# A change to a kernel

A Trainium2 kernel in Tile. Each change is traced through the code before it is run; then its result is given, and at the end why.

## The inputs

From the reference program:

~~~python
D_MODEL = 2048
BATCH = 1
SEQ = 512
DEPTH = 2
DEC_BATCH = 8
DEC_SEQ = 16
PAST_LEN = 512
CHUNK = 64
Q_BLOCK = 128
N_MIXERS = 2
N_SB_LAYERS = (DEPTH + 1) // 2
N_GLA_LAYERS = DEPTH // 2
SB_HEADS = 16
SB_HEAD_DIM = D_MODEL // SB_HEADS
SB_WIDTH = SB_HEADS * SB_HEAD_DIM
GLA_HEADS = 4
GLA_DK = (D_MODEL // 2) // GLA_HEADS
GLA_DV = D_MODEL // GLA_HEADS
GLA_GATE_RANK = 16
GLA_TAU = 16.0
GLA_IN = 2 * GLA_HEADS * GLA_DK + 2 * GLA_HEADS * GLA_DV + GLA_GATE_RANK
EPS = 1e-6
kernel_name = "sb_gla_hybrid_stream_step"
_drawn_inputs = setup_inputs
def setup_inputs(seed: int = 0) -> dict:
    key = jax.random.key(seed)
    ks = jax.random.split(key, 18)
    nrm = lambda k, shape, s: jax.random.normal(k, shape, jnp.float32) * s
    D = D_MODEL
    return {
        "x_prompt": nrm(ks[0], (BATCH, SEQ, D), 1.0),
        "x_sample": nrm(ks[1], (DEC_BATCH, DEC_SEQ, D), 1.0),
        "cache_sb_k": nrm(ks[2], (N_SB_LAYERS, DEC_BATCH, PAST_LEN, SB_HEADS, SB_HEAD_DIM), 1.0),
        "cache_sb_v": nrm(ks[3], (N_SB_LAYERS, DEC_BATCH, PAST_LEN, SB_HEADS, SB_HEAD_DIM), 1.0),
        "state_gla": nrm(ks[4], (N_GLA_LAYERS, DEC_BATCH, GLA_HEADS, GLA_DK, GLA_DV), 1.0),
        "c_prompt": nrm(ks[5], (BATCH, D), 1.0),
        "c_sample": nrm(ks[6], (DEC_BATCH, D), 1.0),
        "w_ada": nrm(ks[7], (DEPTH, D, 3 * D), 0.5 * D ** -0.5),
        "b_ada": nrm(ks[8], (DEPTH, 3 * D), 0.01),
        "norm_g": 1.0 + nrm(ks[9], (DEPTH, D), 0.01),
        "sb_w_in": nrm(ks[10], (N_SB_LAYERS, D, 4 * SB_WIDTH), D ** -0.5),
        "sb_w_out": nrm(ks[11], (N_SB_LAYERS, SB_WIDTH, D), SB_WIDTH ** -0.5),
        "gla_w_in": nrm(ks[12], (N_GLA_LAYERS, D, GLA_IN), D ** -0.5),
        "gla_w_a2": nrm(ks[13], (N_GLA_LAYERS, GLA_GATE_RANK, GLA_HEADS * GLA_DK), GLA_GATE_RANK ** -0.5),
        "gla_b_a": nrm(ks[14], (N_GLA_LAYERS, GLA_HEADS * GLA_DK), 0.1),
        "gla_norm_g": 1.0 + nrm(ks[15], (N_GLA_LAYERS, GLA_HEADS * GLA_DV), 0.01),
        "gla_w_out": nrm(ks[16], (N_GLA_LAYERS, GLA_HEADS * GLA_DV, D), (GLA_HEADS * GLA_DV) ** -0.5),
        "final_norm_g": 1.0 + nrm(ks[17], (D,), 0.01),
    }
def setup_inputs(seed=0):
    import zlib
    import numpy as np
    out = dict(_drawn_inputs(seed))
    spreads = {}
    factors = {'norm_g': 4.673, 'gla_norm_g': 51.159, 'final_norm_g': 31.798, 'gla_b_a': 3.318}
    for name, (base, spread) in spreads.items():
        noise = np.random.default_rng([zlib.crc32(name.encode()), seed]).standard_normal(out[name].shape)
        drawn = base * np.exp(spread * noise) if base else spread * noise
        out[name] = __import__('jax').numpy.asarray(drawn.astype(out[name].dtype))
    for name, factor in factors.items():
        out[name] = (out[name] * factor).astype(out[name].dtype)
    return out
~~~

## The kernel

This version passes the check below. Parts that the changes do not touch are left out, as marked.

~~~python
from contextlib import ExitStack
import concourse.bass as bass
import concourse.tile as tile
from concourse import mybir
from concourse.masks import make_identity
from concourse._compat import with_exitstack
F32 = mybir.dt.float32
F32R = mybir.dt.float32r
U32 = mybir.dt.uint32
BF16 = mybir.dt.bfloat16
AF = mybir.ActivationFunctionType
ALU = mybir.AluOpType
P = 128
D = 2048
KT = D // P
NP = 512
NB = 8
NT = 16
T = NP + NB * NT
NSEQ = NB + 1
HALF = T // 2
PAST = 512
HEADS = 16
GH = 4
NK = 1024
EPS = 1e-6
NEG = -1.0e30
ZSCALE = 128 ** -0.5
TOK = T // P
WR = 4
NKEEP = 5
@with_exitstack
def hybrid_step_kernel(ctx: ExitStack, tc: tile.TileContext, A: dict, O: list):
    nc = tc.nc
    PS = bass.MemoryType.PSUM
    y_p, y_s, kp_o, vp_o, ks_o, vs_o, sp_o, ss_o = O
    mm = nc.tensor.matmul
    act = nc.scalar.activation
    dve = nc.vector
    def load(out, in_):
        nc.sync.dma_start(out=out, in_=in_)
    def store(out, in_):
        nc.sync.dma_start(out=out, in_=in_)
    cp = ctx.enter_context(tc.tile_pool(name="cp", bufs=1))
    hp = ctx.enter_context(tc.tile_pool(name="hp", bufs=1))
    wp = ctx.enter_context(tc.tile_pool(name="wp", bufs=3))
    ps = ctx.enter_context(tc.tile_pool(name="ps", bufs=1, space=PS))
    dp = ctx.enter_context(tc.tile_pool(name="dp", bufs=1, space=bass.MemoryType.DRAM))
    def bank(tag):
        bufs = {"mm": 5, "z": 1, "tp": 2}[tag]
        return ps.tile([P, 512], F32, tag=tag, name=f"ps_{tag}", bufs=bufs)
    ident = cp.tile([P, P], F32, name="ident")
    make_identity(nc, ident)
    mask_p = cp.tile([P, P], F32, name="mask_p")
    nc.gpsimd.memset(mask_p, 0.0)
    nc.gpsimd.affine_select(out=mask_p, in_=mask_p, pattern=[[-1, P]], base=0,
                            channel_multiplier=1, compare_op=ALU.is_gt, fill=NEG)
    mask_n = cp.tile([P, 32], F32, name="mask_n")
# ... lines 59 to 69 left out
    zero_c = cp.tile([P, 1], F32, name="zero_c")
    nc.gpsimd.memset(zero_c, 0.0)
    mhalf = cp.tile([P, TOK], F32, name="mhalf")
    nc.gpsimd.memset(mhalf, -0.5)
    crow = cp.tile([120, P], F32, name="crow")
    load(crow[0:32, :], A["norm_g"].rearrange("l (k d) -> (l k) d", d=P))
    load(crow[32:48, :], A["gla_norm_g"].rearrange("l (k d) -> (l k) d", d=P))
    load(crow[48:56, :], A["gla_b_a"].rearrange("l (k d) -> (l k) d", d=P))
    load(crow[56:120, :], A["b_ada"][:, :2 * D].rearrange("l (k d) -> l k d", d=P))
    cols = cp.tile([P, 120], F32, name="cols")
    sh_t = [cp.tile([P, KT, NSEQ], F32, name=f"sh{i}") for i in range(2)]
    sc_t = [cp.tile([P, KT, NSEQ], F32, name=f"sc{i}") for i in range(2)]
    gate_d = [dp.tile([NSEQ, D], F32, name=f"gate{i}") for i in range(2)]
    hs = [slice(0, HALF), slice(HALF, T)]
    st_d = {n: [[dp.tile([P, w], F32, name=f"{n}_{h}_{d}") for d in range(2)] for h in range(GH)]
            for n, w in (("k", 256), ("v", 512))}
    x1_d = [dp.tile([P, D], F32, name=f"x1_{a}") for a in range(TOK)]
    og_d = [[dp.tile([P, T], F32, name=f"og{l}_{k}") for k in range(KT)] for l in range(2)]
    def wpiece(src, a, n, pool=wp, bufs=2):
        r = wp.tile([P, 1024], F32, tag="wr", name="wr", bufs=WR)[:, :a * n]
        h, lo = (pool.tile([P, 1024], F32R, tag=t, name=t, bufs=bufs)[:, :a * n] for t in ("wh", "wl"))
        load(r.rearrange("p (a n) -> p a n", a=a), src)
        nc.scalar.copy(h, r)
        dve.tensor_tensor(lo, r, h.bitcast(F32), op=ALU.subtract)
        v = "p (a n) -> p a n"
        return h.rearrange(v, a=a), lo.rearrange(v, a=a)
    def ada_mod(pool, wpool, wtag, wbufs, i, k0, n):
        w, each = 64 * n, 4 // n
        acc = bank("mm")
        src = A["w_ada"][i].rearrange("(p kt) (t n) -> p kt t n", kt=KT, t=3)
        for kt in range(0, KT, each):
            r = wpool.tile([P, 1024], F32, tag=wtag, name=wtag, bufs=wbufs)
            for e in range(each):
                load(r[:, 4 * w * e:4 * w * e + 4 * w].rearrange("p (t n) -> p t n", t=2),
                     src[:, kt + e, 0:2, P * k0:P * k0 + 2 * w])
            r4 = r.rearrange("p (e q c) -> p e q c", e=each, q=4)
            for e in range(each):
                for q in range(4):
                    mm(acc[32 * q:32 * q + 32, :w], cT[:, kt + e, :], r4[:, e, q, :],
                       start=kt + e == 0, stop=kt + e == KT - 1)
            if kt + each < KT:
                yield
        row = pool.tile([P, 256], F32, tag="ada_r", name="ada_r", bufs=2)[:, :w]
        dve.tensor_copy(row, acc[:, :w])
        tp = bank("tp")
        ns = n // 2
        for s in range(ns):
            nc.tensor.transpose(tp[:, P * s:P * s + P], row[:, P * s:P * s + P], ident)
        v = tp[:, :P * ns].rearrange("p (s t h r) -> p t h s r", s=ns, t=2, h=2)
        for h in range(2):
            ks = slice(k0 + ns * h, k0 + ns * h + ns)
            def col(c0):
                return cols[:, c0 + ks.start:c0 + ks.stop].unsqueeze(2).to_broadcast([P, ns, NSEQ])
            sh, sc, b0 = sh_t[i][:, ks, :], sc_t[i][:, ks, :], 56 + 32 * i
            dve.tensor_tensor(sh, v[:, 0, h, :, :NSEQ], col(b0), op=ALU.add)
            dve.scalar_tensor_tensor(sc, v[:, 1, h, :, :NSEQ], 1.0, col(b0 + KT), op0=ALU.add, op1=ALU.add)
            dve.tensor_tensor(sc, sc, col(16 * i), op=ALU.mult)
        yield
    def ada_gate(pool, i):
        bias = pool.tile([P, 512], F32, tag="ada_bg", name="ada_bg")
# ... lines 130 to 134 left out
        for kt in range(KT):
            for hf in range(2):
                r = wp.tile([P, 1024], F32, tag="wr", name="wr", bufs=WR)
# ... lines 138 to 150 left out
    def rstd_of(pool, ss, n, name):
        w = ss.shape[1]
        ms = pool.tile([P, w], F32, tag=name + "_ms", name=name + "_ms")
        nc.gpsimd.tensor_scalar(ms, ss, 1.0 / n, EPS, op0=ALU.mult, op1=ALU.add)
        r = pool.tile([P, w], F32, tag=name + "_r", name=name + "_r")
        nc.gpsimd.tensor_tensor(r, ms, mhalf[:, :w], op=ALU.pow)
        return r
    def rstd_row(pool, ss, bc, a):
        r = rstd_of(pool, ss, D, "nrm")
        wide = pool.tile([P, P], F32, tag="rstd_w", name="rstd_w", bufs=2)
        dve.tensor_copy(wide, r.to_broadcast([P, P]))
        tp = bank("tp")
        mm(tp[:, :P], wide, ident, start=True, stop=True)
        nc.scalar.copy(bc[:, P * a:P * a + P], tp[:, :P])
    def modulate(pool, i, kt, xT, bc):
        h = hp.tile([P, T], F32R, tag=f"hh{kt}", name=f"hh{kt}")
        t = pool.tile([P, T], F32, tag="mod", name="mod", bufs=3)
# ... lines 168 to 174 left out
        lo = hp.tile([P, T], F32R, tag=f"hl{kt}", name=f"hl{kt}")
        act(h[:, :NP], t[:, :NP], AF.Identity, bias=b0)
        nc.scalar.copy(h[:, NP:], t[:, NP:])
        dve.scalar_tensor_tensor(lo[:, :NP], t[:, :NP], b0, h[:, :NP].bitcast(F32),
                                 op0=ALU.add, op1=ALU.subtract)
        dve.tensor_tensor(lo[:, NP:], t[:, NP:], h[:, NP:].bitcast(F32), op=ALU.subtract)
        return h, lo
    def x_src(a):
        if a < 4:
            return A["x_prompt"][0, P * a:P * a + P, :]
        return A["x_sample"].rearrange("b t d -> (b t) d")
    FULL = [(4 * n, 4) for n in range(4)]
    fill, rate = iter(()), 1
    def more():
        for _ in range(rate):
            next(fill, None)
    def ws_gemm(hT, w, n0, evac, segs=FULL):
        acc = [[bank("mm") for _ in hs] for _ in range(2)]
        src = w.rearrange("(kt p) n -> p kt n", p=P)
        k_first, k_last = segs[0][0], segs[-1][0] + segs[-1][1] - 1
        for k0, nk in segs:
            wh, wl = wpiece(src[:, k0:k0 + nk, n0:n0 + 256], nk, 256)
            for half in range(2):
                c = slice(P * half, P * half + P)
                for k4 in range(nk):
                    kt = k0 + k4
                    h, lo = hT[kt]
                    for l, r, last in ((wh, h, False), (wh, lo, False), (wl, h, True)):
                        for nt, s in enumerate(hs):
                            mm(acc[half][nt][:, :HALF], l[:, k4, c], r[:, s],
                               start=kt == k_first and l is wh and r is h,
                               stop=kt == k_last and last)
                if k0 == segs[-1][0]:
                    for nt in range(2):
                        evac(half, nt, acc[half][nt][:, :HALF])
            more()
    def hs_gemm256(hT, w, n0, evac, segs=FULL):
        acc = [bank("mm") for _ in range(3)]
        src = w.rearrange("(kt p) n -> p kt n", p=P)
        k_first, k_last = segs[0][0], segs[-1][0] + segs[-1][1] - 1
        for k0, nk in segs:
            wh, wl = wpiece(src[:, k0:k0 + nk, n0:n0 + 256], nk, 256)
            for g in range(3):
                for a in range(2 * g, min(2 * g + 2, TOK)):
                    o = acc[g][:, 256 * (a % 2):256 * (a % 2) + 256]
                    c = slice(P * a, P * a + P)
                    for k4 in range(nk):
                        kt = k0 + k4
                        h, lo = hT[kt]
                        for l, r, first, last in ((h, wh, True, False), (h, wl, False, False), (lo, wh, False, True)):
                            mm(o, l[:, c], r[:, k4, :], start=kt == k_first and first and a % 2 == 0,
                               stop=kt == k_last and last, skip_group_check=True)
                if k0 == segs[-1][0]:
                    for a in range(2 * g, min(2 * g + 2, TOK)):
                        evac(a, acc[g][:, 256 * (a % 2):256 * (a % 2) + 256])
            more()
    def hs_gemm512(hT, w, n0, evac, mid=None, toks=range(TOK), piece=wpiece):
        acc = {a: bank("mm") for a in toks}
        src = w.rearrange("(kt p) n -> p kt n", p=P)
        for pc in range(8):
            if pc == 2 and mid is not None:
                mid()
            for k2 in range(2):
                hT[2 * pc + k2]
            wh, wl = piece(src[:, 2 * pc:2 * pc + 2, n0:n0 + 512], 2, 512)
            for a in toks:
                c = slice(P * a, P * a + P)
                for k2 in range(2):
                    kt = 2 * pc + k2
                    h, lo = hT[kt]
                    for l, r, first, last in ((h, wh, True, False), (h, wl, False, False), (lo, wh, False, True)):
                        mm(acc[a], l[:, c], r[:, k2, :], start=kt == 0 and first, stop=kt == KT - 1 and last)
                if pc == 7:
                    evac(a, acc[a])
            more()
    class Branch(dict):
        def __init__(self, layer):
            self.layer, self.on_chip = layer, {}
        def __missing__(self, kt):
            r = self.on_chip.get(kt)
            if r is None:
                r = wp.tile([P, 1024], F32, tag="wr", name="og_in", bufs=WR)[:, :T]
                load(r, og_d[self.layer][kt])
            h = hp.tile([P, T], F32R, tag=f"hh{kt}", name=f"hh{kt}")
            lo = hp.tile([P, T], F32R, tag=f"hl{kt}", name=f"hl{kt}")
            nc.scalar.copy(h, r)
            dve.tensor_tensor(lo, r, h.bitcast(F32), op=ALU.subtract)
            self[kt] = h, lo
            return self[kt]
    def abreast(units, n):
        going = []
        while units or going:
            while units and len(going) < n:
                going.append(units.pop(0))
            going = [u for u in going if next(u, u) is not u]
    def gate_bc(pool, i, c):
        g = pool.tile([P, 2, 512], F32, tag="gate_bc", name="gate_bc", bufs=2)
        cs = slice(512 * c, 512 * c + 512)
        load(g[:, 0, :], gate_d[i][0, cs].partition_broadcast(P))
        for b in range(NB):
            load(g[NT * b:NT * b + NT, 1, :], gate_d[i][1 + b, cs].partition_broadcast(NT))
        return g
    l0 = ExitStack()
    ad = l0.enter_context(tc.tile_pool(name="ad", bufs=1, reuse_waits="tile"))
    qp = l0.enter_context(tc.tile_pool(name="qp", bufs=2, reuse_waits="tile"))
    cT = ad.tile([P, KT, 32], F32, name="cT")
    nc.gpsimd.memset(cT, 0.0)
    def put(dst, eng, part):
        def evac(half, nt, pt):
            o = dst[:, half, hs[nt]]
            if part:
                dve.tensor_tensor(o, pt, o, op=ALU.add)
            else:
                eng(o, pt)
        return evac
    def put_rows(dst, part):
        def evac(a, pt):
            if part:
                dve.tensor_tensor(dst[:, a, :], pt, dst[:, a, :], op=ALU.add)
            else:
                nc.scalar.copy(dst[:, a, :], pt)
        return evac
    def silu_times(o, z):
        sg = qp.tile([P, HALF], F32, tag="sg", name="sg")
        act(sg, z, AF.Sigmoid)
        dve.tensor_tensor(sg, z, sg, op=ALU.mult)
        dve.tensor_tensor(o, o, sg, op=ALU.mult)
    def put_silu(o):
        def evac(half, nt, pt):
            silu_times(o[:, half, hs[nt]], pt)
        return evac
    def head_tiles():
        q, k = (qp.tile([P, 2, T], F32, tag=n, name=n) for n in ("q", "k"))
        return q, k, qp.tile([P, TOK, 256], F32, tag="v", name="v")
    def project(t, p, segs, part, values=True):
        q, k, v = t
        w, n0, end = A["sb_w_in"][0], 256 * p, segs[-1] == FULL[-1]
        ws_gemm(h1, w, n0 + D, put(k, dve.tensor_copy, part), segs)
        ws_gemm(h1, w, n0, put(q, nc.scalar.copy, part), segs)
        if end:
            key_rows(k, n0)
        if values:
            project_values(v, p, segs, part)
    def project_values(v, p, segs, part):
        w, n0, end = A["sb_w_in"][0], 256 * p, segs[-1] == FULL[-1]
        hs_gemm256(h1, w, n0 + 2 * D, put_rows(v, part), segs)
        if end:
            store(vp_rows[:, n0:n0 + 256].rearrange("(a p) n -> p a n", p=P), v[:, :4, :])
            store(vs_rows[:, n0:n0 + 256], v[:, 4, :])
    kp_rows = kp_o.rearrange("l b t h d -> (l b t) (h d)")
    vp_rows = vp_o.rearrange("l b t h d -> (l b t) (h d)")
    ks_rows = ks_o.rearrange("l b t h d -> (l b t) (h d)")
    vs_rows = vs_o.rearrange("l b t h d -> (l b t) (h d)")
    def key_rows(k, n0):
        kr = qp.tile([P, TOK, 256], F32, tag="kr", name="kr", bufs=1)
        for g in range(3):
            tp = bank("tp")
            toks = range(2 * g, min(2 * g + 2, TOK))
            for a in toks:
                for hh in range(2):
                    c = 256 * (a % 2) + P * hh
                    nc.tensor.transpose(tp[:, c:c + P], k[:, hh, P * a:P * a + P], ident)
            dve.tensor_copy(kr[:, toks.start:toks.stop, :],
                            tp[:, :256 * len(toks)].rearrange("p (a n) -> p a n", n=256))
        store(kp_rows[:, n0:n0 + 256].rearrange("(a p) n -> p a n", p=P), kr[:, :4, :])
        store(ks_rows[:, n0:n0 + 256], kr[:, 4, :])
    h1 = []
    pairs = [head_tiles() for _ in range(2)]
    zg0 = qp.tile([P, 2, T], F32, tag="o", name="zg0")
    with tc.tile_pool(name="st", bufs=1, reuse_waits="tile") as st:
        c9 = st.tile([P, NSEQ, KT], F32, name="c9")
        load(c9[:, 0, :], A["c_prompt"][0].rearrange("(p kt) -> p kt", kt=KT))
        load(c9[:, 1:, :], A["c_sample"].rearrange("r (p kt) -> p r kt", kt=KT))
        dve.tensor_copy(cT[:, :, :NSEQ], c9.rearrange("p r kt -> p kt r"))
        tp = bank("tp")
        nc.tensor.transpose(tp[:, :120], crow, ident[:120, :120])
        dve.tensor_copy(cols, tp[:, :120])
        xT = [hp.tile([P, T], F32, tag=f"hl{kt}", name=f"xT{kt}") for kt in range(KT)]
        bc = st.tile([P, T], F32, name="rstd_bc")
        for a in range(TOK):
            ss2 = st.tile([P, 2], F32, tag="ss2", name="ss2", bufs=2)
            for hf in range(2):
                xr = st.tile([P, 1024], F32, tag="xr", name="xr", bufs=3)
                load(xr, x_src(a)[:, 1024 * hf:1024 * hf + 1024])
                junk = st.tile([P, 1024], BF16, tag="junk", name="junk", bufs=1)
                act(junk, xr, AF.Square, accum_out=ss2[:, hf:hf + 1])
                for k4 in range(2):
                    tp = bank("tp")
                    for s in range(4):
                        c = 512 * k4 + P * s
                        nc.tensor.transpose(tp[:, P * s:P * s + P], xr[:, c:c + P], ident)
                    for s in range(4):
                        e = nc.scalar.copy if s % 2 else dve.tensor_copy
                        e(xT[8 * hf + 4 * k4 + s][:, P * a:P * a + P], tp[:, P * s:P * s + P])
            ss = st.tile([P, 1], F32, tag="ss", name="ss", bufs=2)
            dve.tensor_tensor(ss, ss2[:, 0:1], ss2[:, 1:2], op=ALU.add)
            rstd_row(st, ss, bc, a)
        segs = [(0, 2), (2, 2)] + FULL[1:]
        for n, (k0, nk) in enumerate(segs + [(KT, 0)]):
            if nk:
                for _ in ada_mod(st, st, "ar", 3, 0, k0, nk):
                    pass
            if n:
                for p in range(2):
                    project(pairs[p], p, segs[n - 1:n], n > 1, p == 0)
                ws_gemm(h1, A["sb_w_in"][0], 3 * D, put(zg0, nc.scalar.copy, n > 1), segs[n - 1:n])
            for kt in range(k0, k0 + nk):
                h1.append(modulate(st, 0, kt, xT[kt], bc))
    def rest_of_ada():
        yield from ada_gate(ad, 0)
        for k0, nk in FULL:
            yield from ada_mod(ad, wp, "wr", WR, 1, k0, nk)
        yield from ada_gate(ad, 1)
    fill = rest_of_ada()
    og0, og1 = Branch(0), Branch(1)
    with tc.tile_pool(name="at", bufs=2, reuse_waits="tile") as at:
        zeros = zero_c.to_broadcast([P, 544])
        a_new = [at.tile([P, P], F32, name=f"a_new{m}", bufs=1) for m in range(4)]
        for m in range(4):
            nc.gpsimd.memset(a_new[m], 0.0)
        def stick(z, zn, n):
            w = n + (32 if zn is not None else 0)
            s1 = at.tile([P, 544], F32, tag="s1", name="s1")
            k1 = at.tile([P, 545], F32, tag="k1", name="k1")
            act(k1[:, :n], z, AF.Sigmoid, scale=-ZSCALE)
            act(s1[:, :n], z, AF.Sigmoid, scale=ZSCALE)
            if zn is not None:
                act(k1[:, n:w], zn, AF.Sigmoid, scale=-ZSCALE)
                act(s1[:, n:w], zn, AF.Sigmoid, scale=ZSCALE)
            nc.gpsimd.memset(k1[:, w:w + 1], 1.0)
            kr = k1[:, :w][:, ::-1]
            dve.tensor_tensor_scan(kr, kr, zeros[:, :w], 1.0, ALU.mult, ALU.add)
            return s1, k1
        def prompt_unit(hh, qb, q, k, v, out):
            n = P * (qb + 1)
            qs = slice(P * qb, P * qb + P)
            z = bank("z")
            mm(z[:, :n], q[:, hh, qs], k[:, hh, :n], start=True, stop=True)
            dve.tensor_tensor(z[:, qs], z[:, qs], mask_p, op=ALU.add)
            s1, k1 = stick(z[:, :n], None, n)
            dve.tensor_tensor(s1[:, :n], s1[:, :n], k1[:, 1:n + 1], op=ALU.mult)
            yield
            tp = bank("tp")
            for kb in range(qb + 1):
                c = slice(P * kb, P * kb + P)
                nc.tensor.transpose(tp[:, c], s1[:, c], ident)
            aT = at.tile([P, 5, P], F32, tag="aT", name="aT")
            nc.scalar.copy(aT[:, :qb + 1, :], tp[:, :n].rearrange("p (b t) -> p b t", t=P))
            yield
            o = bank("tp")
            for kb in range(qb + 1):
                mm(o[:, :P], v[:, kb, P * hh:P * hh + P], aT[:, kb, :], start=kb == 0, stop=kb == qb)
            nc.scalar.copy(out[:, hh, qs], o[:, :P])
        def sample_unit(p, m, q, k, v, out):
            tok = slice(NP + 32 * m, NP + 32 * m + 32)
            V, KTs = [], []
            for bi in range(2):
                b = 2 * m + bi
                kc = at.tile([P, 4, 256], F32, tag="kc", name="kc")
                vc = at.tile([P, 4, 256], F32, tag="vc", name="vc", bufs=3)
                for t, s in ((kc, "cache_sb_k"), (vc, "cache_sb_v")):
                    src = A[s][0, b].rearrange("(c p) h d -> p c (h d)", p=P)
                    load(t, src[:, :, 256 * p:256 * p + 256])
                V.append(vc)
                for hh in range(2):
                    tp = bank("tp")
                    for c in range(4):
                        nc.tensor.transpose(tp[:, P * c:P * c + P], kc[:, c, P * hh:P * hh + P], ident)
                    kt = at.tile([P, PAST], F32, tag="kt", name="kt", bufs=4)
                    (nc.scalar.copy if hh else dve.tensor_copy)(kt, tp)
                    KTs.append(kt)
                yield
            z, zn = bank("z"), bank("tp")
            for j in range(4):
                hh, bi = j // 2, j % 2
                mm(z[32 * j:32 * j + 32, :], q[:, hh, tok], KTs[2 * bi + hh], start=True, stop=True)
            for j in range(4):
                hh = j // 2
                mm(zn[32 * j:32 * j + 32, :32], q[:, hh, tok], k[:, hh, tok], start=True, stop=True)
            dve.tensor_tensor(zn[:, :32], zn[:, :32], mask_n, op=ALU.add)
            s1, k1 = stick(z, zn[:, :32], PAST)
            dve.tensor_tensor(s1[:, :PAST], s1[:, :PAST], k1[:, 1:PAST + 1], op=ALU.mult)
            an = a_new[m]
            dve.tensor_tensor(an[:, 32 * m:32 * m + 32], s1[:, PAST:PAST + 32], k1[:, PAST + 1:PAST + 33], op=ALU.mult)
            yield
            aT = at.tile([P, 5, P], F32, tag="aT", name="aT")
            tp = bank("tp")
            for c in range(4):
                nc.tensor.transpose(tp[:, P * c:P * c + P], s1[:, P * c:P * c + P], ident)
            nc.scalar.copy(aT[:, :4, :], tp.rearrange("p (b t) -> p b t", t=P))
            tp = bank("tp")
            nc.tensor.transpose(tp[:, :P], an, ident)
            dve.tensor_copy(aT[:, 4, :], tp[:, :P])
            yield
            o = bank("tp")
            for kb in range(5):
                for j in range(4):
                    hh, bi = j // 2, j % 2
                    hc = slice(P * hh, P * hh + P)
                    rhs = V[bi][:, kb, hc] if kb < 4 else v[:, 4, hc]
                    mm(o[32 * j:32 * j + 32, :P], aT[:, kb, 32 * j:32 * j + 32], rhs,
                       start=kb == 0, stop=kb == 4)
            osb = at.tile([P, P], F32, tag="osb", name="osb")
            dve.tensor_copy(osb, o[:, :P])
            tp = bank("tp")
            nc.tensor.transpose(tp[:, :P], osb, ident)
            for hh in range(2):
                zv = out[:, hh, tok].rearrange("p (b t) -> p b t", b=2)
                ov = tp[:, 64 * hh:64 * hh + 96].rearrange("p (b t) -> p b t", b=2)[:, :, :NT]
                dve.tensor_copy(zv, ov)
        def attention(p):
            q, k, v = pairs[p]
            o = qp.tile([P, 2, T], F32, tag="o", name="o")
            units = []
            for m in range(4):
                units.append(sample_unit(p, m, q, k, v, o))
                for n in (2 * m, 2 * m + 1):
                    units.append(prompt_unit(n // 4, n % 4, q, k, v, o))
            abreast(units, 4)
            return o
        def gate(p, o):
            if p:
                ws_gemm(h1, A["sb_w_in"][0], 256 * p + 3 * D, put_silu(o))
            else:
                for hh in range(2):
                    for s in hs:
                        silu_times(o[:, hh, s], zg0[:, hh, s])
            for hh in range(2):
                if p < LATE:
                    store(og_d[0][2 * p + hh], o[:, hh, :])
                else:
                    og0.on_chip[2 * p + hh] = o[:, hh, :]
        NPAIR = HEADS // 2
        LATE = NPAIR - 2
        outs = []
        for p in range(NPAIR):
            rate = 1 + p % 2
            outs.append(attention(p))
            if p == 0:
                project_values(pairs[1][2], 1, FULL, False)
            if 1 <= p < NPAIR - 1:
                pairs.append(head_tiles())
                project(pairs[p + 1], p + 1, FULL, False)
            if p < LATE:
                gate(p, outs[p])
        for p in range(LATE, NPAIR):
            gate(p, outs[p])
        for kt in og0.on_chip:
            og0[kt]
        for _ in fill:
            pass
    l0.close()
    wa = cp.tile([P, KT, 32], F32R, name="wa")
    wr = wp.tile([P, 1024], F32, tag="wr", name="wr", bufs=WR)[:, :256].rearrange("p (k n) -> p k n", k=KT)
    load(wr, A["gla_w_in"][0].rearrange("(kt p) n -> p kt n", p=P)[:, :, 6144:6160])
    nc.scalar.copy(wa[:, :, :16], wr)
    dve.tensor_tensor(wa[:, :, 16:], wr, wa[:, :, :16].bitcast(F32), op=ALU.subtract)
    h2 = []
    with tc.tile_pool(name="o0", bufs=1, reuse_waits="tile") as po:
        ss4 = po.tile([P, TOK, 4], F32, name="ss4")
        xT = po.tile([P, KT, T], F32, name="xT1")
        bc = po.tile([P, T], F32, name="rstd_bc1")
        for c in range(4):
            cs = slice(512 * c, 512 * c + 512)
            xc = po.tile([P, TOK, 512], F32, tag="xc", name="xc", bufs=2)
            got = {}
            def mid():
                got["g"] = gate_bc(po, 0, c)
                for a in range(TOK):
                    load(xc[:, a, :], x_src(a)[:, cs])
            def add(a, pt):
                t = po.tile([P, 512], F32, tag="gy", name="gy", bufs=2)
                dve.tensor_tensor(t, pt, got["g"][:, a // 4, :], op=ALU.mult)
                dve.tensor_tensor(xc[:, a, :], xc[:, a, :], t, op=ALU.add)
                store(x1_d[a][:, cs], xc[:, a, :])
                junk = po.tile([P, 512], F32, tag="junk", name="junk", bufs=1)
                act(junk, xc[:, a, :], AF.Square, accum_out=ss4[:, a, c:c + 1])
                tp = bank("tp")
                for s in range(4):
                    nc.tensor.transpose(tp[:, P * s:P * s + P], xc[:, a, P * s:P * s + P], ident)
                nc.scalar.copy(xT[:, 4 * c:4 * c + 4, P * a:P * a + P], tp.rearrange("p (s t) -> p s t", s=4))
                if c == 3:
                    ss = po.tile([P, 1], F32, tag="ss", name="ss", bufs=2)
                    dve.tensor_reduce(out=ss, in_=ss4[:, a, :], axis=mybir.AxisListType.X, op=ALU.add)
                    rstd_row(po, ss, bc, a)
            hs_gemm512(og0, A["sb_w_out"][0], 512 * c, add, mid)
        for kt in range(KT):
            h2.append(modulate(po, 1, kt, xT[:, kt, :], bc))
    with tc.tile_pool(name="gl", bufs=1, reuse_waits="tile") as gl:
        mask_g = [gl.tile([P, P], F32, name=f"mask_g{n}") for n in range(2)]
# ... lines 565 to 571 left out
        reset = gl.tile([P, T], BF16, name="reset")
# ... lines 573 to 575 left out
        qz = [gl.tile([P, 2, P], F32, name=f"qz{n}") for n in range(2)]
# ... lines 577 to 580 left out
        for kt in range(KT):
# ... lines 582 to 585 left out
        alr = gl.tile([32, T], F32, name="alr")
        for nt, s in enumerate(hs):
            dve.tensor_copy(alr[:, s], acc[nt][:32, :HALF])
        def decay(h):
            b = gl.tile([P, 2, T], F32, tag="b", name="b")
            wa2 = gl.tile([32, 256], F32, tag="wa2", name="wa2")
            for n in range(2):
                load(wa2[16 * n:16 * n + 16, :], A["gla_w_a2"][0][:, 256 * h:256 * h + 256])
            y = gl.tile([P, 2, T], F32, tag="y", name="y")
# ... lines 595 to 608 left out
        IT = 1.0 / 16.0
        b = decay(0)
        for h in range(GH):
            bp = b[:, :, :NP].rearrange("p d (c t) -> p d c t", t=P)
            bs = b[:, :, NP:].rearrange("p d (c t) -> p d c t", t=NT)
            e1 = gl.tile([P, 2, 4], F32, tag="e1", name="e1", bufs=2)
            el = gl.tile([P, 2, 4], F32, tag="el", name="el", bufs=2)
            ed = gl.tile([P, 2, 4], F32, tag="ed", name="ed", bufs=2)
            es = gl.tile([P, 2, NB], F32, tag="es", name="es", bufs=2)
# ... lines 618 to 624 left out
            m = gl.tile([P, 2, 4], F32, tag="m", name="m", bufs=2)
# ... lines 626 to 629 left out
            qT = gl.tile([P, 2, T], F32, tag="q", name="q", bufs=2)
            kT = gl.tile([P, 2, T], F32, tag="k", name="k", bufs=2)
            def put(dst, sign, f, b=b):
                def evac(half, nt, pt):
                    e = gl.tile([P, HALF], F32, tag="e", name="e", bufs=2)
                    act(e, b[:, half, hs[nt]], AF.Exp, scale=sign * IT)
                    dve.scalar_tensor_tensor(dst[:, half, hs[nt]], pt, f, e, op0=ALU.mult, op1=ALU.mult)
                return evac
            v = gl.tile([P, TOK, 512], F32, tag="v", name="v")
            def values():
                hs_gemm512(h2, w_in, 2 * NK + 512 * h, lambda a, pt: nc.scalar.copy(v[:, a, :], pt))
# ... lines 641 to 649 left out
            sr = gl.tile([P, 4, T], F32, tag="sr", name="sr")
            def gates():
                for g2 in range(2):
                    def put_r(half, nt, pt, g2=g2):
                        kt = 2 * g2 + half
                        e = gl.tile([P, HALF], F32, tag="e", name="e", bufs=2)
                        act(e, pt, AF.Exp, scale=-1.0)
                        dve.tensor_scalar(e, e, 1.0e37, 1.0, op0=ALU.min, op1=ALU.add)
                        dve.reciprocal(e, e)
                        gc = cols[:, 32 + 4 * h + kt:33 + 4 * h + kt]
                        dve.scalar_tensor_tensor(sr[:, kt, hs[nt]], pt, gc, e, op0=ALU.mult, op1=ALU.mult)
                    ws_gemm(h2, w_in, 2 * NK + D + 512 * h + 256 * g2, put_r)
            if last:
                raw = [gl.tile([P, 2, T], F32, tag=n, name=n + "_raw", bufs=2) for n in ("q", "k")]
            else:
                gates()
            def attend(t0, mask):
                c = slice(t0, t0 + P)
                pt = bank("tp")
                for dt in range(2):
                    mm(pt[:, :P], kT[:, dt, c], qT[:, dt, c], start=dt == 0, stop=dt == 1)
                a = gl.tile([P, P], F32, tag="aT", name="aT", bufs=2)
                nc.gpsimd.memset(a, 0.0)
                dve.copy_predicated(a, mask.bitcast(U32), pt[:, :P])
                return a
            def finish(t0, o):
                s1 = gl.tile([P, 1], F32, tag="oss", name="oss", bufs=2)
                on = gl.tile([P, 512], F32, tag="on", name="on")
# ... lines 678 to 695 left out
            kd = gl.tile([P, 2, P], F32, tag="kd", name="kd")
# ... lines 697 to 704 left out
            for x, n, name in ((tp[:, :256], 256, "k"), (v[:, 4, :], 512, "v")):
                hi = gl.tile([P, n], F32R, tag=name + "hi", name=name + "hi")
                lo = gl.tile([P, n], F32R, tag=name + "lo", name=name + "lo")
# ... lines 708 to 711 left out
                out = gl.tile([112, 4, n], F32R, tag=name + "st", name=name + "st")
# ... lines 713 to 719 left out
            def prompt_core(S):
                for c in range(4):
                    t0 = P * c
                    a = attend(t0, mask_g[0])
                    if c:
                        s1 = gl.tile([P, 2, 512], F32, tag="S1", name="S1")
# ... lines 726 to 738 left out
                    kr = gl.tile([P, 256], F32, tag="kr", name="kr", bufs=3)
                    nc.scalar.copy(kr, tp[:, :256])
                    yield
                    for dt in range(2):
# ... lines 743 to 746 left out
                        if c:
                            dve.scalar_tensor_tensor(S[:, dt, :], S[:, dt, :], el[:, dt, c:c + 1], u,
                                                     op0=ALU.mult, op1=ALU.add)
                    yield
                store(sp_o[0, 0, h].rearrange("(d p) v -> p d v", p=P), S)
            def sample_core():
# ... lines 753 to 756 left out
                for e in range(2):
                    for dt in range(2):
                        s0s = []
                        for m in range(4):
                            s0 = gl.tile([P, 512], F32, tag="s0", name="s0", bufs=5)
                            load(s0, A["state_gla"][0, 2 * m + e, h, P * dt:P * dt + P, :])
                            s0s.append(s0)
                        for m in range(4):
                            mm(o[32 * m:32 * m + 32, :], qz[e][:, dt, 32 * m:32 * m + 32], s0s[m],
                               start=False, stop=e == 1 and dt == 1, skip_group_check=True)
                        yield
                        for m in range(4):
# ... lines 769 to 771 left out
                            dve.scalar_tensor_tensor(s0s[m], s0s[m], es[:, dt, 2 * m + e:2 * m + e + 1], pt,
                                                     op0=ALU.mult, op1=ALU.add)
                            store(ss_o[0, 2 * m + e, h, P * dt:P * dt + P, :], s0s[m])
                            if m % 2:
                                yield
                finish(NP, o)
            S = gl.tile([P, 2, 512], F32, tag="S", name="S")
# ... lines 779 to 781 left out
            for s in range(4):
                if last:
                    dve.tensor_tensor(sr[:, s, :], raw[s // 2][:, s % 2, :], sr[:, s, :], op=ALU.mult)
                    og1.on_chip[4 * h + s] = sr[:, s, :]
                    og1[4 * h + s]
                else:
                    store(og_d[1][4 * h + s], sr[:, s, :])
    with tc.tile_pool(name="o1", bufs=1, reuse_waits="tile") as po:
        ss4 = po.tile([P, TOK, 4], F32, name="ss4f")
        x2 = po.tile([P, TOK, D], F32, name="x2")
        gf = po.tile([P, D], F32, name="gf")
        for c in range(4):
            cs = slice(512 * c, 512 * c + 512)
            got = {}
            def mid():
                if c == 0:
                    load(gf, A["final_norm_g"].partition_broadcast(P))
                got["g"] = gate_bc(po, 1, c)
                for a in range(TOK):
                    load(x2[:, a, cs], x1_d[a][:, cs])
            def add(a, pt):
                t = po.tile([P, 512], F32, tag="gy", name="gy", bufs=2)
                dve.tensor_tensor(t, pt, got["g"][:, a // 4, :], op=ALU.mult)
                dve.tensor_tensor(x2[:, a, cs], x2[:, a, cs], t, op=ALU.add)
                junk = po.tile([P, 512], F32, tag="junk", name="junk", bufs=1)
                act(junk, x2[:, a, cs], AF.Square, accum_out=ss4[:, a, c:c + 1])
                if c < 3:
                    nc.gpsimd.tensor_tensor(x2[:, a, cs], x2[:, a, cs], gf[:, cs], op=ALU.mult)
                    return
                ss = po.tile([P, 1], F32, tag="ssf", name="ssf", bufs=2)
                dve.tensor_reduce(out=ss, in_=ss4[:, a, :], axis=mybir.AxisListType.X, op=ALU.add)
                r = rstd_of(po, ss, D, "fin")
                dst = y_p[0, P * a:P * a + P, :] if a < 4 else y_s.rearrange("b t d -> (b t) d")
                dve.scalar_tensor_tensor(x2[:, a, cs], x2[:, a, cs], r, gf[:, cs], op0=ALU.mult, op1=ALU.mult)
                store(dst[:, cs], x2[:, a, cs])
                act(x2[:, a, :1024], x2[:, a, :1024], AF.Copy, scale=r)
                store(dst[:, :1024], x2[:, a, :1024])
                (nc.gpsimd if a < 4 else dve).tensor_scalar(x2[:, a, 1024:1536], x2[:, a, 1024:1536], r, None,
                                                            op0=ALU.mult)
                store(dst[:, 1024:1536], x2[:, a, 1024:1536])
            if c < 3:
                hs_gemm512(og1, A["gla_w_out"][0], 512 * c, add, mid)
                continue
            kept = []
            for toks in ((0, 1, 2), (3,), (4,)):
                todo = iter(range(8))
                def piece(*what):
                    n = next(todo)
                    if n < len(kept):
                        return kept[n]
                    if n >= NKEEP:
                        return wpiece(*what)
                    kept.append(wpiece(*what, po, NKEEP))
                    return kept[n]
                hs_gemm512(og1, A["gla_w_out"][0], 512 * c, add, mid if toks[0] == 0 else None, toks, piece)
_INS = ["x_prompt", "x_sample", "cache_sb_k", "cache_sb_v", "state_gla", "c_prompt", "c_sample",
        "w_ada", "b_ada", "norm_g", "sb_w_in", "sb_w_out", "gla_w_in", "gla_w_a2", "gla_b_a",
        "gla_norm_g", "gla_w_out", "final_norm_g"]
_OUTS = [(1, 512, 2048), (8, 16, 2048), (1, 1, 512, 16, 128), (1, 1, 512, 16, 128),
         (1, 8, 16, 16, 128), (1, 8, 16, 16, 128), (1, 1, 4, 256, 512), (1, 8, 4, 256, 512)]
def kernel(**inputs):
    import numpy as _np
    import concourse.bacc as _bacc
    import concourse.tile as _tile
    from concourse.bass_utils import run_bass_kernel_spmd as _run
    nc = _bacc.Bacc("TRN2", target_bir_lowering=False, num_devices=1, dynamic_dma_scratch_size=1024)
    arrays, args = {}, {}
    for name in _INS:
        a = _np.ascontiguousarray(inputs[name])
        arrays[f"in_{name}_dram"] = a
        args[name] = nc.dram_tensor(f"in_{name}_dram", a.shape, mybir.dt.from_np(a.dtype), kind="ExternalInput").ap()
    outs = [nc.dram_tensor(f"out_{i}_dram", shape, F32, kind="ExternalOutput").ap() for i, shape in enumerate(_OUTS)]
    with _tile.TileContext(nc, schedule_with_timeline_sim=True) as tc:
        hybrid_step_kernel(tc, args, outs)
    r = _run(nc, [arrays], core_ids=[0])
    return tuple(r.results[0][f"out_{i}_dram"] for i in range(len(_OUTS)))
~~~

## The check

Each version is built for the chip and then run in the instruction-level simulator with its race detector on. The run must end, and the outputs must be finite and agree with the reference within bounds. A version can fail by a data race, a semaphore race, a deadlock, NaN or inf, wrong values, a read of memory that it has not written, or a refusal by the build. The simulator fills memory that was never written with NaN and refuses most reads of bytes that still belong to an earlier tile. Tile gives a tile its slot at its first write; tiles of one tag take their slots in the order in which the code first writes them, while other ready work may be reordered; a deadlock over slots is found when the kernel is built.

## Change 1, to the kernel above

~~~diff
--- before.py
+++ after.py
@@ -28,7 +28,6 @@
 ZSCALE = 128 ** -0.5
 TOK = T // P
 WR = 4
-NKEEP = 5
 @with_exitstack
 def hybrid_step_kernel(ctx: ExitStack, tc: tile.TileContext, A: dict, O: list):
     nc = tc.nc
@@ -247,6 +246,21 @@
                 if pc == 7:
                     evac(a, acc[a])
             more()
+    def by_groups(pool, keep):
+        def gemm(hT, w, n0, evac, mid):
+            kept = []
+            for toks in ((0, 1, 2), (3,), (4,)):
+                todo = iter(range(8))
+                def piece(*what):
+                    n = next(todo)
+                    if n < len(kept):
+                        return kept[n]
+                    if n >= keep:
+                        return wpiece(*what)
+                    kept.append(wpiece(*what, pool, keep))
+                    return kept[n]
+                hs_gemm512(hT, w, n0, evac, mid if toks[0] == 0 else None, toks, piece)
+        return gemm
     class Branch(dict):
         def __init__(self, layer):
             self.layer, self.on_chip = layer, {}
@@ -308,7 +322,7 @@
         return q, k, qp.tile([P, TOK, 256], F32, tag="v", name="v")
     def project(t, p, segs, part, values=True):
         q, k, v = t
-        w, n0, end = A["sb_w_in"][0], 256 * p, segs[-1] == FULL[-1]
+        w, n0, end = A["sb_w_in"][0], 256 * p, sum(segs[-1]) == KT
         ws_gemm(h1, w, n0 + D, put(k, dve.tensor_copy, part), segs)
         ws_gemm(h1, w, n0, put(q, nc.scalar.copy, part), segs)
         if end:
@@ -316,7 +330,7 @@
         if values:
             project_values(v, p, segs, part)
     def project_values(v, p, segs, part):
-        w, n0, end = A["sb_w_in"][0], 256 * p, segs[-1] == FULL[-1]
+        w, n0, end = A["sb_w_in"][0], 256 * p, sum(segs[-1]) == KT
         hs_gemm256(h1, w, n0 + 2 * D, put_rows(v, part), segs)
         if end:
             store(vp_rows[:, n0:n0 + 256].rearrange("(a p) n -> p a n", p=P), v[:, :4, :])
@@ -350,29 +364,29 @@
         nc.tensor.transpose(tp[:, :120], crow, ident[:120, :120])
         dve.tensor_copy(cols, tp[:, :120])
         xT = [hp.tile([P, T], F32, tag=f"hl{kt}", name=f"xT{kt}") for kt in range(KT)]
+        xl = [st.tile([P, 512], F32, name=f"xl{n}") for n in range(4 * TOK - KT)]
         bc = st.tile([P, T], F32, name="rstd_bc")
         for a in range(TOK):
-            ss2 = st.tile([P, 2], F32, tag="ss2", name="ss2", bufs=2)
-            for hf in range(2):
-                xr = st.tile([P, 1024], F32, tag="xr", name="xr", bufs=3)
-                load(xr, x_src(a)[:, 1024 * hf:1024 * hf + 1024])
-                junk = st.tile([P, 1024], BF16, tag="junk", name="junk", bufs=1)
-                act(junk, xr, AF.Square, accum_out=ss2[:, hf:hf + 1])
-                for k4 in range(2):
-                    tp = bank("tp")
-                    for s in range(4):
-                        c = 512 * k4 + P * s
-                        nc.tensor.transpose(tp[:, P * s:P * s + P], xr[:, c:c + P], ident)
-                    for s in range(4):
-                        e = nc.scalar.copy if s % 2 else dve.tensor_copy
-                        e(xT[8 * hf + 4 * k4 + s][:, P * a:P * a + P], tp[:, P * s:P * s + P])
+            ss4 = st.tile([P, 4], F32, tag="ss4", name="ss4", bufs=2)
+            for q in range(4):
+                n = 4 * a + q
+                xr = hp.tile([P, 512], F32, tag=f"hh{n}", name="xr") if n < KT else xl[n - KT]
+                load(xr, x_src(a)[:, 512 * q:512 * q + 512])
+                junk = st.tile([P, 512], BF16, tag="junk", name="junk", bufs=1)
+                act(junk, xr, AF.Square, accum_out=ss4[:, q:q + 1])
+                tp = bank("tp")
+                for s in range(4):
+                    nc.tensor.transpose(tp[:, P * s:P * s + P], xr[:, P * s:P * s + P], ident)
+                for s in range(4):
+                    e = nc.scalar.copy if s % 2 else dve.tensor_copy
+                    e(xT[4 * q + s][:, P * a:P * a + P], tp[:, P * s:P * s + P])
             ss = st.tile([P, 1], F32, tag="ss", name="ss", bufs=2)
-            dve.tensor_tensor(ss, ss2[:, 0:1], ss2[:, 1:2], op=ALU.add)
+            dve.tensor_reduce(out=ss, in_=ss4, axis=mybir.AxisListType.X, op=ALU.add)
             rstd_row(st, ss, bc, a)
         segs = [(0, 2), (2, 2)] + FULL[1:]
         for n, (k0, nk) in enumerate(segs + [(KT, 0)]):
             if nk:
-                for _ in ada_mod(st, st, "ar", 3, 0, k0, nk):
+                for _ in ada_mod(st, st, "ar", 6, 0, k0, nk):
                     pass
             if n:
                 for p in range(2):
@@ -485,11 +499,9 @@
         def attention(p):
             q, k, v = pairs[p]
             o = qp.tile([P, 2, T], F32, tag="o", name="o")
-            units = []
-            for m in range(4):
-                units.append(sample_unit(p, m, q, k, v, o))
-                for n in (2 * m, 2 * m + 1):
-                    units.append(prompt_unit(n // 4, n % 4, q, k, v, o))
+            S = [sample_unit(p, m, q, k, v, o) for m in range(4)]
+            U = [prompt_unit(n // 4, n % 4, q, k, v, o) for n in range(8)]
+            units = [S[0], U[0], S[1], U[1], S[2], U[2], S[3], U[3]] + U[:3:-1]
             abreast(units, 4)
             return o
         def gate(p, o):
@@ -819,21 +831,7 @@
                 (nc.gpsimd if a < 4 else dve).tensor_scalar(x2[:, a, 1024:1536], x2[:, a, 1024:1536], r, None,
                                                             op0=ALU.mult)
                 store(dst[:, 1024:1536], x2[:, a, 1024:1536])
-            if c < 3:
-                hs_gemm512(og1, A["gla_w_out"][0], 512 * c, add, mid)
-                continue
-            kept = []
-            for toks in ((0, 1, 2), (3,), (4,)):
-                todo = iter(range(8))
-                def piece(*what):
-                    n = next(todo)
-                    if n < len(kept):
-                        return kept[n]
-                    if n >= NKEEP:
-                        return wpiece(*what)
-                    kept.append(wpiece(*what, po, NKEEP))
-                    return kept[n]
-                hs_gemm512(og1, A["gla_w_out"][0], 512 * c, add, mid if toks[0] == 0 else None, toks, piece)
+            (hs_gemm512 if c < 3 else by_groups(po, 5))(og1, A["gla_w_out"][0], 512 * c, add, mid)
 _INS = ["x_prompt", "x_sample", "cache_sb_k", "cache_sb_v", "state_gla", "c_prompt", "c_sample",
         "w_ada", "b_ada", "norm_g", "sb_w_in", "sb_w_out", "gla_w_in", "gla_w_a2", "gla_b_a",
         "gla_norm_g", "gla_w_out", "final_norm_g"]
~~~

### Trace

1. Hunks in order.
 - `NKEEP` is removed.
 - `by_groups(pool, keep)` is added, holding the old `kept`/`piece` loop.
 - `project` and `project_values` compute `end` as `sum(segs[-1]) == KT`.
 - In `st`: four `xl` tiles are added. `xr` becomes [P,512], on hp tags `hh0..hh15` and then `xl`. `junk` is [P,512], `ss2` becomes `ss4` with a `tensor_reduce`, and tag `ar` goes from 3 to 6 buffers.
 - `attention`: the unit order changes.
 - The tail of `o1` calls `by_groups(po, 5)` when `c == 3`.

2. Does any name break? The only printed uses of `NKEEP` were in the removed loop. `gemm(hT, w, n0, evac, mid)` takes the same five positional arguments as `hs_gemm512`. `piece(*what)` receives (src, 2, 512), so `wpiece(src, 2, 512, pool, 5)` matches `wpiece(src, a, n, pool, bufs)`. Pieces 0..4 are kept by the first token group. Pieces 5..7 use wp each time. Group (3,) gets n=0..4 from `kept` and then 5..7 fresh. `todo` is rebound before each `hs_gemm512` call, and `piece` is called only inside it. The five po buffers cover the five kept tiles.

3. The `end` flag: the segments are (0,2), (2,2), (4,4), (8,4), (12,4), with sums 2, 4, 8, 12, 16. Only the last gives 16, as did `FULL[-1]`.

4. Prologue indices: n = 4a+q. For a=0 the tags are hh0..hh3, for a=3 hh12..hh15, and for a=4 n-KT is 0..3, which fits `range(4 * TOK - KT)` = 4 tiles. For q=3, s=3 the source columns are 1536+384 and the destination is xT[15], columns P*a, so block 15 lands in tile 15. Each xr is loaded in full before its reads. `ss4` columns 0..3 are all written by `accum_out` before the [P,4] to [P,1] reduce. That reduce is fp32 in SBUF on VectorE, the same form as in `add`. `rstd_of` then gets w=1.

5. Tag reuse: can `h` of `modulate` overwrite an xr that is still being read? Both are tiles of tag `hh{kt}` with one buffer, so the first write of `h` waits for the Square and the four transposes of that xr. Those depend on nothing that `h` produces; `bc` is a separate tile. The slot takes the larger size, 2560 bytes, which `modulate` already required. `xl{n}` tiles carry distinct names, like `sh{i}` in the one-buffer pool cp, so they do not share a slot.

6. Space, in bytes per partition.
 - st: c9 576, xl 8192, bc 2560, junk 1024, ar 24576, ada_r 2048, rstd_w 1024, mod 7680, six small slots 192. Sum 47872.
 - cp printed, with `wa`: about 6560. hp 32*2560 = 81920. wp 16384+16384 = 32768.
 - ad printed: cT 2048, ada_bg 2048, ada_r 2048 = 6144.
 - qp: sg 2560, q, k, v and o 10240 each, kr 5120 = 48640.
 - Total 223904. The Trainium skill's SBUF page gives 224 KiB = 229376 active; less the 1024 of scratch asked for, that is 228352. This leaves 4448.

7. How much can the hidden lines add? The gl phase is a yardstick. Its printed tiles sum to about 106176 and, with cp, hp and wp at 121248, reach 227424. That phase fits in the passing kernel, so hidden cp tiles are at most about 928. About 3520 then remains for hidden tiles of `ada_gate` and `modulate`. The left-out lines cannot be read, but one more [P,512] tile would still fit. The printed sum shows no overflow.

8. Six `ar` buffers: `ada_mod` fills each r completely (4*128*2 = 1024 columns, or 4*256). The seventh load waits for the matmuls of the first, as the fourth did before. No consumer changed.

9. Attention units: `U[:3:-1]` is U7, U6, U5, U4, so all 12 units run once. The rounds of `abreast` (sample steps A..E, prompt steps 1..3) are:
 - R1 S0A U0.1 S1A U1.1; R2 S0B U0.2 S1B U1.2; R3 S0C U0.3 S1C U1.3.
 - R4 S0D S1D S2A U2.1; R5 S0E S1E S2B U2.2; R6 S2C U2.3 S3A U3.1.
 - R7 S2D S3B U3.2 U7.1; R8 S2E S3C U3.3 U7.2; R9 S3D U7.3 U6.1 U5.1.
 - R10 S3E U6.2 U5.2 U4.1; R11 U6.3 U5.3 U4.2; R12 U4.3.

10. `s1`, two buffers, order U0 U1 S0 S1 U2 S2 U3 U7 S3 U6 U5 U4. Each takes the slot of the one two back. S0 (R3) follows U0.2 (R2), U2 (R4) follows S0D, U7 (R7) follows S2D, U5 (R9) follows S3D, and U4 (R10) follows U6.2. `aT`: U2 (R5) follows S0E, U7 (R8) follows S2E, S3 (R9) follows U3.3, U5 (R10) follows S3E, and U4 (R11) follows U6.3. All of these releases lie earlier in the code.

11. `kt`, four buffers: do R1 and R2 close a cycle? S0A and S1A fill all four. S0B's first kt needs one of S0A's released, which happens in S0C at `mm(z[...], KTs[2 * bi + hh])` with j=0 and, for S0A's second, j=2. Those two read only S0A's tiles and need z, free after U1.1. The first is ready, so it goes ahead; S0B's first kt copy then follows, with j=1 and j=2 behind it, and the kt copies release the two tp banks.

12. S1B is the altered case, since its two tp tiles now come before U1.2's. Their release needs S1C j=0 and j=2, hence S0's z released. The readers of z are `act(k1[:, :n], z)` and `act(s1[:, :n], z)`, independent of zn. S0's s1 takes U0's slot, freed by U0.2, whose tp precedes S1B's. S0's k1 takes U0's, freed in U0.1. The chain runs forward and needs nothing from U1.2. With U1.2 ahead of S1B's samples it would have been the dangerous wait; it is not on this path.

13. `vc`, three buffers: S1B's vc waits for S0E. S2A (R4) now precedes S0E, and S2A's tp tiles precede S0E's `o`, so S2A's kc load must not sit behind that vc load on the sync queue. kc is another tag, and its slot is free once S0B's transposes are done. The load is therefore ready work that may be placed first. S2A's own vc waits for S1E and is read only in S2E. S2A's kt tiles replace S0B's, freed by j=1 and j=3 of S0C. S3B's vc waits for S2E, which needs the S3B transposes from kc, not that vc. No cycle results.

14. Numerics: each unit writes its own `out` slice. U order does not alter any sum, and the `a_new[m]` tiles are separate. The sum of squares is merely split in four.

15. Weighing: the riskiest new dependence is S2A's kc load in front of the waiting vc load, closed by the separate tag in `kc = at.tile(..., tag="kc")` and its free slot. The riskiest new write is `h` over xr in `hh{kt}`, closed by the one-slot tag. The residual doubts are the hidden tiles in the space sum and the slot order in attention. The forecast is a pass.

Verdict before the run: it passes the check (chance of passing: 84 in 100).

### Result

The version passed the check.

## Why change 1 passed

A near version deadlocked:

~~~text
DeadlockException: Deadlock detected!
Tile ada_bg_10208 (needed by I-10209, InstDMACopy from kernel.py::40) is waiting for a slot of tag 'ada_bg' (without tag= or offset=, a tile's tag is its name) of pool 'ad' (bufs=1); all of that tag's slots are held by ada_bg_3518.
Tile vc_2978 (needed by I-2980, InstDMACopy from kernel.py::40) is waiting for a slot of tag 'vc' (without tag= or offset=, a tile's tag is its name) of pool 'at' (bufs=3); all of that tag's slots are held by vc_2914, vc_2932, vc_2960.
[cut]
~~~

From that version to this one:

~~~diff
--- before.py
+++ after.py
@@ -502,5 +502,5 @@
             S = [sample_unit(p, m, q, k, v, o) for m in range(4)]
             U = [prompt_unit(n // 4, n % 4, q, k, v, o) for n in range(8)]
-            units = [S[0],S[1],U[3],S[2],U[7],S[3],U[2],U[6],U[5],U[1],U[4],U[0]]
+            units = [S[0], U[0], S[1], U[1], S[2], U[2], S[3], U[3]] + U[:3:-1]
             abreast(units, 4)
             return o
~~~

The place most likely to break is tag `vc` in `sample_unit`: three buffers, and each sample unit takes two tiles, one in each of its first two steps. Both are read together by the matmuls of its last step (`rhs = V[bi][:, kb, hc]`), so a unit that holds one tile cannot finish without the second.

The near version began `[S[0],S[1],U[3],S[2],...`. With `abreast(units, 4)` three sample units took one `vc` each in the first round. The fourth `vc` was S[0]'s second, and no holder could finish. That fits the message: `vc_2978` waits, with all slots held by `vc_2914`, `vc_2932` and `vc_2960`. The unit names are inferred. The `ada_bg` line is likely a consequence, but `ada_gate` is partly left out.

Here `units = [S[0], U[0], S[1], U[1], ...` admits only two sample units at first. The order of first writes is S0, S1, S0, S1, S2, S2, S3, S3. S0 owns its pair before S1's second tile waits, so S0 finishes and frees two slots. S1 and S2 then hold three, S1 with its pair; later S2 has its pair beside one tile of S3. Some unit can always finish. The slot rule comes from the stated check, the counts from the code.

On a chip. No chip run of this version is shown, and a pass in the simulator leaves that open.

The trace in hindsight. The forecast was right. Step 13 decided it, though it never says that S0 holds both tiles, and step 15 ranks the `kc` load above the `vc` count.

Tile gives any free slot, which makes these false:
- Step 13, "S2A's own vc waits for S1E": S0E frees two slots, S1B takes one and S2A the other.
- Step 12, "Their release needs S1C j=0 and j=2": the `kt` slots freed by j=2 and j=3 of S0C serve S1B. Step 13 gives those freed by j=1 and j=3 to S2A: "S2A's kt tiles replace S0B's".

Step 12, "With U1.2 ahead of S1B's samples it would have been the dangerous wait": the earlier kernel had that order and passed.

Steps 7 and 15 rested on left-out lines; the pass settles the space doubt and the attention slot order.

To carry over. When a change reorders generators run abreast, list the first writes of each tag and check, at every wait, that some unit can make the last use of one of its tiles without the tile waited for; here three units with one of three `vc` slots each deadlock, and two do not.
